# Scratch destinations of the ScalarE row-square pass in the token-major transpose and bf16-split stage

A Trainium2 kernel in raw Bass, reviewed for correctness before it was run.

## The reference

~~~python
import jax, jax.numpy as jnp
from jax import lax
import numpy as np
D_MODEL = 1024
BATCH = 1
SEQ = 256
DEPTH = 1
DEC_BATCH = 8
DEC_SEQ = 1
PAST_LEN = 2048
PAGE_SIZE = 128
N_META = 16
D_RNN = D_MODEL
N_GATE_BLOCKS = 16
GATE_BW = D_RNN // N_GATE_BLOCKS
CONV_W = 4
LRU_C = 8.0
N_HEADS = 16
HEAD_DIM = 64
N_KV = 2
GROUP = N_HEADS // N_KV
D_ATTN = N_HEADS * HEAD_DIM
D_KV = N_KV * HEAD_DIM
WINDOW = 128
BLOCK = 128
OFF_Q = D_RNN
OFF_K = OFF_Q + D_ATTN
OFF_V = OFF_K + D_KV
OFF_GR = OFF_V + D_KV
OFF_GA = OFF_GR + D_RNN
D_IN = OFF_GA + D_ATTN
D_MIX = D_RNN + D_ATTN
N_EXPERTS = 32
TOP_K = 4
D_FF = D_MODEL
SWIGLU_LIMIT = 7.0
SWIGLU_ALPHA = 1.702
MOE_BLOCK = 128
EPS = 1e-6
kernel_name = "hawk_swa_sink_moe_step"
def rmsnorm(x, g):
    xf = x.astype(jnp.float32)
    y = xf * lax.rsqrt(jnp.mean(xf * xf, axis=-1, keepdims=True) + EPS)
    return (y * g.astype(jnp.float32)).astype(x.dtype)
def alibi_slopes():
    return 2.0 ** (-8.0 * jnp.arange(1, N_HEADS + 1, dtype=jnp.float32) / N_HEADS)
def split_in(h, w_in):
    z = h @ w_in
    return (z[..., :OFF_Q], z[..., OFF_Q:OFF_K], z[..., OFF_K:OFF_V], z[..., OFF_V:OFF_GR], z[..., OFF_GR:OFF_GA], z[..., OFF_GA:D_IN])
def causal_conv(x_ext, w, b):
    T = x_ext.shape[1] - (CONV_W - 1)
    out = b
    for j in range(CONV_W):
        out = out + w[j] * x_ext[:, j:j + T]
    return out
def rg_lru(x, is_first, h0, w_rg, b_rg, w_ig, b_ig, lam):
    f32 = jnp.float32
    xf = x.astype(f32)
    xb = xf.reshape(xf.shape[:-1] + (N_GATE_BLOCKS, GATE_BW))
    r = jax.nn.sigmoid(jnp.einsum('btnc,ncd->btnd', xb, w_rg.astype(f32)).reshape(xf.shape) + b_rg.astype(f32))
    i = jax.nn.sigmoid(jnp.einsum('btnc,ncd->btnd', xb, w_ig.astype(f32)).reshape(xf.shape) + b_ig.astype(f32))
    log_a = -LRU_C * r * jax.nn.softplus(-lam.astype(f32))
    a = jnp.exp(log_a)
    mult = jnp.sqrt(-jnp.expm1(2.0 * log_a))
    mult = jnp.where(is_first[None, :, None], jnp.ones_like(mult), mult)
    b = mult * i * xf
    def step(h, inp):
        a_t, b_t = inp
        h_new = a_t * h + b_t
        return h_new, h_new
    h_last, hs = lax.scan(step, h0.astype(f32), (jnp.swapaxes(a, 0, 1), jnp.swapaxes(b, 0, 1)))
    return jnp.swapaxes(hs, 0, 1).astype(x.dtype), h_last
def window_attend(q, k, v, qpos, kpos, sinks):
    f32 = jnp.float32
    B, N, Q = q.shape[0], q.shape[1], q.shape[2]
    qg = q.reshape(B, N, Q, N_KV, GROUP, HEAD_DIM).astype(f32)
    s = jnp.einsum('bnqkgd,bnskd->bnkgqs', qg, k.astype(f32)) * (HEAD_DIM ** -0.5)
    dist = qpos[:, :, None] - kpos[:, None, :]
    mask = (kpos[:, None, :] >= 0) & (dist >= 0) & (dist < WINDOW)
    slopes = alibi_slopes().reshape(N_KV, GROUP)
    s = s - slopes[None, None, :, :, None, None] * dist.astype(f32)[None, :, None, None]
    s = jnp.where(mask[None, :, None, None], s, -jnp.inf)
    sink = jnp.broadcast_to(sinks.astype(f32).reshape(N_KV, GROUP)[None, None, :, :, None, None], s.shape[:-1] + (1,))
    p = jax.nn.softmax(jnp.concatenate([s, sink], axis=-1), axis=-1)[..., :-1]
    o = jnp.einsum('bnkgqs,bnskd->bnqkgd', p, v.astype(f32))
    return o.reshape(B, N, Q, D_ATTN).astype(q.dtype)
def to_blocks(t, pad_front, pad_end):
    tp = jnp.pad(t, ((0, 0), (pad_front, pad_end), (0, 0), (0, 0)))
    return tp.reshape((t.shape[0], -1, BLOCK) + tuple(t.shape[2:]))
def with_prev_block(tb):
    prev = jnp.concatenate([jnp.zeros_like(tb[:, :1]), tb[:, :-1]], axis=1)
    return jnp.concatenate([prev, tb], axis=2)
def merge_branches(y_rnn, y_attn, g_rnn, g_attn, w_out):
    m = jnp.concatenate([jax.nn.sigmoid(g_rnn) * y_rnn, jax.nn.sigmoid(g_attn) * y_attn], axis=-1)
    return m @ w_out
def moe(h, w_router, b_router, w_up, b_up, w_down, b_down):
    shp = h.shape
    t = h.reshape(-1, D_MODEL)
    T = t.shape[0]
    logits = (t @ w_router + b_router).astype(jnp.float32)
    top_v, top_i = lax.top_k(logits, TOP_K)
    wts = jax.nn.softmax(top_v, axis=-1)
    A = T * TOP_K
    flat_e = top_i.reshape(-1).astype(jnp.int32)
    flat_tok = jnp.arange(A, dtype=jnp.int32) // TOP_K
    flat_w = wts.reshape(-1)
    order = jnp.argsort(flat_e)
    e_sorted = flat_e[order]
    counts = jnp.zeros((N_EXPERTS,), jnp.int32).at[flat_e].add(1)
    padded = ((counts + (MOE_BLOCK - 1)) // MOE_BLOCK) * MOE_BLOCK
    ends = jnp.cumsum(padded).astype(jnp.int32)
    start_padded = ends - padded
    start_sorted = (jnp.cumsum(counts) - counts).astype(jnp.int32)
    rank = jnp.arange(A, dtype=jnp.int32) - start_sorted[e_sorted]
    dest = start_padded[e_sorted] + rank
    n_blk = -(-A // MOE_BLOCK) + N_EXPERTS
    n_rows = n_blk * MOE_BLOCK
    buf_tok = jnp.full((n_rows,), T, dtype=jnp.int32).at[dest].set(flat_tok[order])
    buf_w = jnp.zeros((n_rows,), jnp.float32).at[dest].set(flat_w[order])
    blk_start = jnp.arange(n_blk, dtype=jnp.int32) * MOE_BLOCK
    blk_expert = jnp.minimum(jnp.sum((ends[None, :] <= blk_start[:, None]).astype(jnp.int32), axis=1), N_EXPERTS - 1)
    t_pad = jnp.concatenate([t, jnp.zeros((1, D_MODEL), t.dtype)], axis=0)
    xin = t_pad[buf_tok].reshape(n_blk, MOE_BLOCK, D_MODEL)
    def run(args):
        xb, e = args
        z = xb @ w_up[e] + b_up[e]
        x_glu = jnp.minimum(z[:, ::2], SWIGLU_LIMIT)
        x_lin = jnp.clip(z[:, 1::2], -SWIGLU_LIMIT, SWIGLU_LIMIT)
        y = x_glu * jax.nn.sigmoid(SWIGLU_ALPHA * x_glu) * (x_lin + 1.0)
        return y @ w_down[e] + b_down[e]
    yb = lax.map(run, (xin, blk_expert)).reshape(n_rows, D_MODEL)
    out = jnp.zeros((T + 1, D_MODEL), jnp.float32).at[buf_tok].add(yb.astype(jnp.float32) * buf_w[:, None])[:T]
    return out.astype(h.dtype).reshape(shp)
def setup_inputs(seed: int = 0) -> dict:
    key = jax.random.key(seed)
    ks = jax.random.split(key, 28)
    f32 = jnp.float32
    def nrm(k, shape, scale):
        return jax.random.normal(k, shape, f32) * scale
    w_buf = min(WINDOW, PAST_LEN)
    a0 = jax.random.uniform(ks[15], (DEPTH, D_RNN), f32, 0.9, 0.999)
    return {
        "x_prompt": nrm(ks[0], (BATCH, SEQ, D_MODEL), 1.0),
        "x_sample": nrm(ks[1], (DEC_BATCH, DEC_SEQ, D_MODEL), 1.0),
        "cache_k": nrm(ks[2], (DEPTH, DEC_BATCH, w_buf, N_KV, HEAD_DIM), 1.0),
        "cache_v": nrm(ks[3], (DEPTH, DEC_BATCH, w_buf, N_KV, HEAD_DIM), 1.0),
        "state_conv": nrm(ks[4], (DEPTH, DEC_BATCH, CONV_W - 1, D_RNN), 1.0),
        "state_h": nrm(ks[5], (DEPTH, DEC_BATCH, D_RNN), 0.5),
        "meta_tokens": nrm(ks[6], (N_META, D_MODEL), 1.0),
        "norm_mix": 1.0 + nrm(ks[7], (DEPTH, D_MODEL), 0.02),
        "w_in": nrm(ks[8], (DEPTH, D_MODEL, D_IN), D_MODEL ** -0.5),
        "conv_w": nrm(ks[9], (DEPTH, CONV_W, D_RNN), CONV_W ** -0.5),
        "conv_b": nrm(ks[10], (DEPTH, D_RNN), 0.01),
        "w_rg": nrm(ks[11], (DEPTH, N_GATE_BLOCKS, GATE_BW, GATE_BW), GATE_BW ** -0.5),
        "b_rg": nrm(ks[12], (DEPTH, D_RNN), 0.01),
        "w_ig": nrm(ks[13], (DEPTH, N_GATE_BLOCKS, GATE_BW, GATE_BW), GATE_BW ** -0.5),
        "b_ig": nrm(ks[14], (DEPTH, D_RNN), 0.01),
        "lru_lambda": jnp.log(a0) - jnp.log1p(-a0),
        "attn_sinks": nrm(ks[16], (DEPTH, N_HEADS), 0.5),
        "w_out": nrm(ks[17], (DEPTH, D_MIX, D_MODEL), D_MIX ** -0.5),
        "norm_ffn": 1.0 + nrm(ks[18], (DEPTH, D_MODEL), 0.02),
        "w_router": nrm(ks[19], (DEPTH, D_MODEL, N_EXPERTS), D_MODEL ** -0.5),
        "b_router": nrm(ks[20], (DEPTH, N_EXPERTS), 0.01),
        "w_up": nrm(ks[21], (DEPTH, N_EXPERTS, D_MODEL, 2 * D_FF), D_MODEL ** -0.5),
        "b_up": nrm(ks[22], (DEPTH, N_EXPERTS, 2 * D_FF), 0.01),
        "w_down": nrm(ks[23], (DEPTH, N_EXPERTS, D_FF, D_MODEL), D_FF ** -0.5),
        "b_down": nrm(ks[24], (DEPTH, N_EXPERTS, D_MODEL), 0.01),
        "norm_final": 1.0 + nrm(ks[25], (D_MODEL,), 0.02),
    }
def reference(x_prompt, x_sample, cache_k, cache_v, state_conv, state_h, meta_tokens, norm_mix, w_in, conv_w, conv_b, w_rg, b_rg, w_ig, b_ig, lru_lambda, attn_sinks, w_out, norm_ffn, w_router, b_router, w_up, b_up, w_down, b_down, norm_final):
    B_p = x_prompt.shape[0]
    B_s, T_s = x_sample.shape[0], x_sample.shape[1]
    L = N_META + x_prompt.shape[1]
    xp = jnp.concatenate([jnp.broadcast_to(meta_tokens.astype(x_prompt.dtype)[None], (B_p, N_META, D_MODEL)), x_prompt], axis=1)
    xs = x_sample
    pad_front = (-N_META) % BLOCK
    pad_end = (-(pad_front + L)) % BLOCK
    Lp = pad_front + L + pad_end
    qpos_p = (jnp.arange(Lp, dtype=jnp.int32) - pad_front).reshape(Lp // BLOCK, BLOCK)
    kpos_p = jnp.concatenate([qpos_p - BLOCK, qpos_p], axis=1)
    first_p = jnp.arange(L, dtype=jnp.int32) == 0
    w_p = min(WINDOW, L)
    w_buf = cache_k.shape[2]
    qpos_s = (PAST_LEN + jnp.arange(T_s, dtype=jnp.int32))[None]
    kpos_s = jnp.concatenate([PAST_LEN - w_buf + jnp.arange(w_buf, dtype=jnp.int32), qpos_s[0]])[None]
    first_s = jnp.zeros((T_s,), dtype=bool)
    nk_p, nv_p, nc_p, nh_p = [], [], [], []
    nk_s, nv_s, nc_s, nh_s = [], [], [], []
    for l in range(DEPTH):
        h = rmsnorm(xp, norm_mix[l])
        xr, q, k, v, g_rnn, g_attn = split_in(h, w_in[l])
        conv_in = jnp.pad(xr, ((0, 0), (CONV_W - 1, 0), (0, 0)))
        y_rnn, h_last = rg_lru(causal_conv(conv_in, conv_w[l], conv_b[l]), first_p, jnp.zeros((B_p, D_RNN), jnp.float32), w_rg[l], b_rg[l], w_ig[l], b_ig[l], lru_lambda[l])
        k4 = k.reshape(B_p, L, N_KV, HEAD_DIM)
        v4 = v.reshape(B_p, L, N_KV, HEAD_DIM)
        qb = to_blocks(q.reshape(B_p, L, N_HEADS, HEAD_DIM), pad_front, pad_end)
        kw = with_prev_block(to_blocks(k4, pad_front, pad_end))
        vw = with_prev_block(to_blocks(v4, pad_front, pad_end))
        y_attn = window_attend(qb, kw, vw, qpos_p, kpos_p, attn_sinks[l]).reshape(B_p, Lp, D_ATTN)[:, pad_front:pad_front + L]
        xp = xp + merge_branches(y_rnn, y_attn, g_rnn, g_attn, w_out[l])
        xp = xp + moe(rmsnorm(xp, norm_ffn[l]), w_router[l], b_router[l], w_up[l], b_up[l], w_down[l], b_down[l])
        nk_p.append(k4[:, L - w_p:])
        nv_p.append(v4[:, L - w_p:])
        nc_p.append(conv_in[:, -(CONV_W - 1):])
        nh_p.append(h_last)
        h = rmsnorm(xs, norm_mix[l])
        xr, q, k, v, g_rnn, g_attn = split_in(h, w_in[l])
        conv_in = jnp.concatenate([state_conv[l].astype(xr.dtype), xr], axis=1)
        y_rnn, h_last = rg_lru(causal_conv(conv_in, conv_w[l], conv_b[l]), first_s, state_h[l], w_rg[l], b_rg[l], w_ig[l], b_ig[l], lru_lambda[l])
        k_all = jnp.concatenate([cache_k[l].astype(k.dtype), k.reshape(B_s, T_s, N_KV, HEAD_DIM)], axis=1)
        v_all = jnp.concatenate([cache_v[l].astype(v.dtype), v.reshape(B_s, T_s, N_KV, HEAD_DIM)], axis=1)
        y_attn = window_attend(q.reshape(B_s, 1, T_s, N_HEADS, HEAD_DIM), k_all[:, None], v_all[:, None], qpos_s, kpos_s, attn_sinks[l]).reshape(B_s, T_s, D_ATTN)
        xs = xs + merge_branches(y_rnn, y_attn, g_rnn, g_attn, w_out[l])
        xs = xs + moe(rmsnorm(xs, norm_ffn[l]), w_router[l], b_router[l], w_up[l], b_up[l], w_down[l], b_down[l])
        nk_s.append(k_all[:, -w_buf:])
        nv_s.append(v_all[:, -w_buf:])
        nc_s.append(conv_in[:, -(CONV_W - 1):])
        nh_s.append(h_last)
    y_prompt = rmsnorm(xp, norm_final)[:, N_META:]
    y_sample = rmsnorm(xs, norm_final)
    return (y_prompt, y_sample, jnp.stack(nk_p), jnp.stack(nv_p), jnp.stack(nc_p), jnp.stack(nh_p), jnp.stack(nk_s), jnp.stack(nv_s), jnp.stack(nc_s), jnp.stack(nh_s))
_drawn_inputs = setup_inputs
def setup_inputs(seed=0):
    import zlib
    import numpy as np
    out = dict(_drawn_inputs(seed))
    spreads = {}
    factors = {'b_rg': 25.01, 'b_ig': 12.166, 'b_up': 8.0, 'b_down': 8.0, 'norm_final': 7.877}
    for name, (base, spread) in spreads.items():
        noise = np.random.default_rng([zlib.crc32(name.encode()), seed]).standard_normal(out[name].shape)
        drawn = base * np.exp(spread * noise) if base else spread * noise
        out[name] = __import__('jax').numpy.asarray(drawn.astype(out[name].dtype))
    for name, factor in factors.items():
        out[name] = (out[name] * factor).astype(out[name].dtype)
    return out
~~~

## The kernel before

This version failed with a data race:

~~~text
RaceCondition: Single-core race (core 0)
WRITE(h_tok) without proper synchronization with prior op WRITE(h_tok) which is Activation instruction #180, but this WRITE is only synchronized with Activation instructions through #177.
Prior Instruction I-1057 : ACT Activation wait:S[h2_tr]>=1 out=[dt.bfloat16@h_tok_set+2048:[[6144, 128], [1, 128]], dt.float32@ss_set:[[24, 128], [1, 1]]] in=[dt.float32@bank2_set:[[512, 128], [1, 128]], 0, 1, 0] func=ActivationFunctionType.Square  update:S[squares]++1
Current Instruction I-1059 : ACT Activation out=[dt.bfloat16@h_tok_set+2048:[[6144, 72], [1, 128]], dt.float32@ss_set+16:[[24, 72], [1, 1]]] in=[dt.float32@bank2_set+256:[[512, 72], [1, 128]], 0, 1, 0] func=ActivationFunctionType.Square  update:S[squares]++1
~~~

Parts that the change does not touch are left out, as marked.

~~~python
from collections import namedtuple
from contextlib import ExitStack
import numpy as np
import concourse.bass as bass
from concourse import mybir
F32 = mybir.dt.float32
BF16 = mybir.dt.bfloat16
I32 = mybir.dt.int32
U32 = mybir.dt.uint32
ALU = mybir.AluOpType
ACT = mybir.ActivationFunctionType
AX = mybir.AxisListType
P = 128
D = 1024
KB = D // P
SEQ, N_META, B_S = 256, 16, 8
L = SEQ + N_META
T = L + B_S
TAIL = T - 2 * P
TAIL_P = L - 2 * P
TILES = ((0, P), (P, P), (2 * P, TAIL))
NT = SEQ + B_S
TRIO = 64 + B_S
CONV_W = 4
PAD = CONV_W - 1
N_HEADS, HEAD, N_KV = 16, 64, 2
GROUP = N_HEADS // N_KV
WINDOW = 128
OFF_Q, OFF_K = D, 2 * D
OFF_GR = OFF_K + 2 * N_KV * HEAD
OFF_GA = OFF_GR + D
E_N, TOP_K = 32, 4
LIMIT, ALPHA = 7.0, 1.702
EPS = 1e-6
LRU_C = 8.0
SLOPES = [2.0 ** (-8.0 * (h + 1) / N_HEADS) for h in range(N_HEADS)]
CAP = 64
PAIRS = E_N // 2
ROUNDS = -(-NT // CAP)
NB = 512
RING = 8
SLOT = 4096
UP_LOADS = KB
PAIR_LOADS = UP_LOADS + KB // 2
HALF = 8
BLOCK = 2048
COLS = 256
W_IN_ORDER = ([OFF_K] + [COLS * i for i in range(4)] + [OFF_Q + COLS * i for i in range(4)]
              + [OFF_GR + COLS * i for i in range(4)] + [OFF_GA + COLS * i for i in range(4)])
N_WIN, N_WOUT = len(W_IN_ORDER), D * 2 // P // 2
TRUNK = N_WIN + N_WOUT
BLK_XR, BLK_Q, BLK_GR, BLK_GA = 2, 2 + KB, 2 + 2 * KB, 2 + 3 * KB
ATT = BLK_Q + 5
C_ID, C_IOTA = 0, P
C_KEEP = P + CAP * ROUNDS
C_DQ = C_KEEP
C_D2 = C_DQ + 3 * P
KEYS2 = L - P
C_DD = C_D2 + KEYS2 + N_META
C_TRI = C_DD + P
C_TRIO = C_TRI + P
C_SEL = C_TRIO + TRIO
C_SL2 = C_SEL + E_N
C_SLD = C_SL2 + N_KV
C_OH2 = C_SLD + 1
C_OHD = C_OH2 + N_KV * N_HEADS
C_END = C_OHD + N_HEADS
MASKED = -1e30
# ... lines 69 to 90 left out
ORDER = (4, 5, 6, 7, 0, 1, 2, 3)
SPARES = (4, 9)
# ... lines 93 to 99 left out
SEMS = """
# ... lines 101 to 114 left out
def program(nc, c_in, vec_cols, x_cols, conv_states, h_states, gate_w, key_cols, cache_k, cache_v, state_conv, w_in,
# ... lines 116 to 119 left out
    with ctx:
        def sb(name, shape, dt=F32):
            return ctx.enter_context(nc.sbuf_tensor(name, shape, dt))
        s = namedtuple("Semaphores", SEMS)(*[ctx.enter_context(nc.semaphore(n)) for n in SEMS])
        ring_full = [ctx.enter_context(nc.semaphore(f"ring_full{i}")) for i in range(RING)]
        block_full = [ctx.enter_context(nc.semaphore(f"block_full{i}")) for i in range(HALF)]
        bank = [ctx.enter_context(nc.psum_tensor(f"bank{i}", [P, NB], F32)) for i in range(8)]
# ... lines 127 to 141 left out
        NRM, CW, CB, BR, BI, LAM, NFF = 0, 8, 40, 48, 56, 64, 72
# ... lines 143 to 145 left out
        stat = sb("stat", [P, 16])
        ss = sb("ss", [P, 3, KB])
        rp = sb("rp", [P, 3, 4], BF16)
        rt = sb("rt", [P, 2], BF16)
# ... lines 150 to 159 left out
        used = [0]
        def at(base, shape, dt=F32, parts=P):
            size = int(np.prod(shape)) * (2 if dt == BF16 else 4) // 4
            v = area[0:parts, base:base + size]
            used[0] = max(used[0], base + size)
            if dt != F32:
# ... lines 166 to 175 left out
        MOE = 7040
# ... lines 177 to 198 left out
        LG = E_N + TOP_K
# ... lines 200 to 225 left out
        norm_b, junk = extra0[:, 0, 0:D], extra1[:, 0, :]
        parts = h_tok[:, :, :].rearrange("p a d -> p (a d)").bitcast(BF16).rearrange("p (t i d) -> p t i d", t=2, i=3)
        gw = (gw0, gw1)
        upper = ring[:, RING // 2:RING, :].rearrange("p a b -> p (a b)")
# ... lines 230 to 252 left out
        BY_END = (2, 0, 1)
        LAST_ORDER = (0, 2, 4, 1, 3)
# ... lines 255 to 258 left out
        def _(eng):
# ... lines 260 to 335 left out
                            slot = ring_place(n)[0]
                            eng.wait_ge(s.ring_used, PAIR_LOADS * PAIRS * rnd + 2 * PAIR_LOADS * it + (n - RING + 1))
                            expert_dma(2 * it + n // PAIR_LOADS, n % PAIR_LOADS, ring[:, slot, :], ring_full[slot])
            for step, t in enumerate(BY_END):
                eng.wait_ge(s.y_final, step + 2)
                if t == 0:
                    eng.dma_start(y_prompt[0, 0:P, :], h_tok[:, 0, :]).then_inc(s.stored, 16)
                elif t == 1:
                    for half, cols in enumerate((slice(0, NB), slice(NB, D))):
                        eng.wait_ge(s.y_final, step + half + 2)
                        eng.dma_start(y_prompt[0, P:2 * P, cols], h_tok[:, 1, cols]).then_inc(s.stored, 16)
                else:
                    eng.wait_ge(s.y_final, 2)
                    for half in range(2):
                        eng.dma_start(y_sample[:, 0, NB * half:NB * (half + 1)], h_tok[64 * half:64 * half + B_S, 2, 0:NB])\
                           .then_inc(s.stored, 16)
            eng.wait_ge(s.stored, 16 * (5 + 5))
            eng.wait_ge(s.window_stored, 16 * 10)
        @block.gpsimd
        def _(eng):
            eng.memset(ones[:, :], 1.0).then_inc(s.zeroed, 1)
            eng.memset(ones_f, 1.0).then_inc(s.zeroed, 1)
            eng.memset(xr[:, :, 0:PAD], 0.0).then_inc(s.zeroed, 1)
            eng.memset(q_t[:, :, 0:N_META], 0.0).then_inc(s.zeroed, 1)
            eng.memset(m_t[:, 0:KB, 0:N_META], 0.0).then_inc(s.zeroed, 1)
            eng.memset(q2z[:, :, :], 0.0).then_inc(s.zeroed, 1)
            eng.memset(qdz[:, :, :], 0.0).then_inc(s.zeroed, 1)
            eng.memset(p_2[:, KEYS2:P + 32], 0.0).then_inc(s.zeroed, 1)
            eng.memset(xt[:, :, :], 0.0).then_inc(s.zeroed, 1)
            eng.memset(x_tail[:, :], 0.0).then_inc(s.zeroed, 1)
            for j in range(KB):
                eng.wait_ge(s.gate_evac, 3 * j + 3)
                eng.wait_ge(s.ix_ready, j)
                eng.tensor_tensor(b_t[:, j, :], b_t[:, j, :], xc[:, j, :], ALU.mult).then_inc(s.ix_ready, 1)
            eng.wait_ge(s.xr_ready, KB)
            eng.tensor_copy(conv_out[:, :, :], xr[:, :, L:PAD + T]).then_inc(s.conv_staged, 1)
            eng.wait_ge(s.ix_ready, KB)
            eng.wait_ge(s.lru_step, 2 * KB + 3)
            eng.tensor_copy(h_out[:, :, :], xc[:, :, L - 1:T]).then_inc(s.h_staged, 1)
            eng.wait_ge(s.gr_sig, 1)
            for g in range(KB // 2):
                r = slice(2 * g, 2 * g + 2)
                eng.tensor_tensor(m_t[:, r, N_META:T], g_r[:, r, N_META:T], xc[:, r, N_META:T], ALU.mult)\
                   .then_inc(s.rnn_gated, 1)
            for m in range(KB):
                cols = slice(P * m, P * (m + 1))
                for i in range(2):
                    eng.wait_ge(s.split_copy, 6 * m + 2 * i + 1)
                    if i:
                        eng.wait_ge(s.split_sub, 4 * m + 1)
                    eng.tensor_tensor(rs[:, :, :], rs[:, :, :] if i else x_tok[:, :, cols], parts[:, :, i, cols],
                                      ALU.subtract).then_inc(s.split_sub, 1)
                    r = slice(0, 64) if i == 0 else slice(0, 32)
                    eng.wait_ge(s.split_copy, 6 * m + 2 * i + 2)
                    eng.tensor_tensor(rs_tail[r, :], rs_tail[r, :], h_tail[r, cols], ALU.subtract).then_inc(s.split_sub, 1)
            eng.wait_ge(s.rstd_ready, 1)
            for i in range(3):
                eng.tensor_copy(rp[:, i, 0:3], rr[:, 0:3] if i else stat[:, 9:12]).then_inc(s.rp_step, 1)
                eng.wait_ge(s.rp_step, 3 * i + 1)
                r = slice(0, TRIO - (0, 8, 40)[i])
                eng.tensor_copy(rt[r, 0:1], rp[r, i, 2:3]).then_inc(s.rp_step, 1)
                eng.tensor_tensor(rr[:, 0:3], rr[:, 0:3] if i else stat[:, 9:12], rp[:, i, 0:3], ALU.subtract)\
                   .then_inc(s.rp_step, 1)
                eng.wait_ge(s.rp_step, 3 * i + 3)
        @block.scalar
        def _(eng):
            act = eng.activation
            eng.wait_ge(s.consts_set, 2)
            act(stat[:, 12:13], eps[:, :], ACT.Sqrt)
            eng.dma_start(keep[:, :], c_in[:, 0:C_KEEP]).then_inc(s.consts_loaded, 16)
            eng.wait_ge(s.rows_loaded, 16)
            for half, sem in enumerate((s.xa_loaded, s.xb_loaded)):
                eng.wait_ge(sem, 16)
                for k in range(KB // 2 * half, KB // 2 * (half + 1), 2):
                    act(xn[:, k, :], x_raw[:, k, :], ACT.Copy, scale=vec[:, NRM + k:NRM + k + 1]).then_inc(s.xn_a, 1)
            act(sq[:, 0:KB // 2, :], x_raw[:, 0:KB // 2, :], ACT.Square).then_inc(s.sq_done, 1)
            eng.wait_ge(s.sum_done, 1)
            act(rstd_b, bank[7][:, 0:T], ACT.Sqrt, bias=eps[:, :], scale=1.0 / D).then_inc(s.sum_root, 1)
            eng.wait_ge(s.sp_in, 1)
            act(sm[:, 8:16], sm[:, 0:8], ACT.Exp).then_inc(s.sp_exp, 1)
            def evac(n, dst, **kw):
                eng.wait_ge(s.proj_done, n + 1)
                return act(dst, proj_bank(n)[:, 0:dst.shape[-1]], kw.pop("func", ACT.Copy), **kw)
            def gate_evacs(j):
                eng.wait_ge(s.gate_done, 2 * j + 1)
                act(a_t[:, j, :], bank[4][:, 0:T], ACT.Sigmoid, bias=vec[:, BR + j:BR + j + 1]).then_inc(s.gate_evac, 1)
                eng.wait_ge(s.gate_done, 2 * j + 2)
                for h in range(2):
                    here, there = slice(64 * h, 64 * h + 64), slice(64 - 64 * h, 128 - 64 * h)
                    act(b_t[there, j, :], bank[5][here, 0:T], ACT.Sigmoid, bias=vec[here, BI + j:BI + j + 1])\
                        .then_inc(s.gate_evac, 1)
            eng.wait_ge(s.zeroed, 3)
            for j in range(KB):
                evac(BLK_XR + j, xr[:, j, PAD:PAD + T]).then_inc(s.xr_ready, 1)
                act(xc[:, j, :], proj_bank(BLK_XR + j)[:, 0:T], ACT.Identity, bias=vec[:, CB + j:CB + j + 1],
                    scale=vec[:, CW + 8 * PAD + j:CW + 8 * PAD + j + 1]).then_inc(s.proj_evac, 1)
                if j == 2:
                    for kv in range(N_KV):
                        eng.wait_ge(s.kd_tr, kv + 1)
                        act(kd[:, kv, :], bank[6 + kv][:, 0:T], ACT.Copy).then_inc(s.kd_ready, 1)
                if j >= 1:
                    gate_evacs(j - 1)
            eng.dma_start(new_conv_s, state_conv[0, :, 1:PAD, :]).then_inc(s.stored, 16)
            for cache, new in ((cache_k, new_k_s), (cache_v, new_v_s)):
                eng.dma_start(new[0, :, 0:WINDOW - 1], cache[0, :, 1:WINDOW]).then_inc(s.stored, 16)
            def attention_exp(j):
                for p in range(2):
                    col = 16 * (j % 2) + 8 * p
                    h = 2 * j + p
                    eng.wait_ge(s.negmax, h + 1)
                    act(sm[:, col + 4:col + 6], sm[:, col + 2:col + 4], ACT.Exp, bias=sinks[:, h:h + 1])\
                        .then_inc(s.sink_exp, 1)
                    buf = probs[:, 2 * (j % 2) + p, :]
                    for i, (lo, hi) in enumerate(((0, P), (P, 3 * P))):
                        act(buf[:, lo:hi], buf[:, lo:hi], ACT.Exp, bias=sm[:, col + 2 + i:col + 3 + i],
                            accum_out=sm[:, col + i:col + i + 1]).then_inc(s.exp_done, 1)
            def extra_exp(n, buf, width):
                col = 32 + 6 * n
                eng.wait_ge(s.x_negmax, n + 1)
                act(sm[:, col + 2:col + 3], sm[:, col + 1:col + 2], ACT.Exp, bias=snk[:, n:n + 1])\
                    .then_inc(s.x_sink_exp, 1)
                act(buf[:, 0:width], buf[:, 0:width], ACT.Exp, bias=sm[:, col + 1:col + 2],
                    accum_out=sm[:, col:col + 1]).then_inc(s.x_exp, 1)
            for n in range(BLK_Q, 2 * N_WIN):
                st, j = n - ATT, (n - BLK_Q) % KB
                if n < BLK_GR:
                    evac(n, q_t[:, j, N_META:T], scale=HEAD ** -0.5).then_inc(s.proj_evac, 1)
                elif n < BLK_GA:
                    if j == 0:
                        eng.wait_ge(s.drive_ready, 1)
                    evac(n, g_r[:, j, N_META:T]).then_inc(s.proj_evac, 1)
                else:
                    if j == 0:
                        eng.wait_ge(s.conv_staged, 1)
                        eng.wait_ge(s.conv_ready, KB)
                        eng.dma_start(conv_cols, conv_out[:, :, :]).then_inc(s.stored, 16)
                    evac(n, g_a[:, j, N_META:T], func=ACT.Copy if j < KB // 2 else ACT.Sigmoid).then_inc(s.proj_evac, 1)
                if n == BLK_Q:
                    gate_evacs(KB - 1)
                elif n < BLK_Q + 3:
                    if n == BLK_Q + 1:
                        eng.wait_ge(s.gate_evac, 3 * KB)
                        eng.wait_ge(s.kc_ready, 1)
                    for i in range(4 * (j - 1), 4 * (j - 1) + 4):
                        act(tanh_t[:, i, :], a_t[:, i, :], ACT.Tanh, scale=decay[:, i:i + 1]).then_inc(s.tanh_ready, 1)
                        eng.wait_ge(s.tanh_ready, i + 1)
                        act(a_t[:, i, :], a_t[:, i, :], ACT.Exp, scale=decay[:, KB + i:KB + i + 1]).then_inc(s.decay_ready, 1)
                if n == BLK_Q + 3:
                    eng.wait_ge(s.var_ready, KB)
                    act(tanh_t[:, :, :], tanh_t[:, :, :], ACT.Sqrt).then_inc(s.mult_ready, 1)
                if st > 0 and st % 2 == 1 and st <= 2 * KB + 1:
                    if st >= 3:
                        eng.wait_ge(s.pt_done, 2 * (st // 2 - 1) + 1)
                        if st >= 5:
                            eng.wait_ge(s.pv_done, st // 2 - 1)
                        act(pt[:, 0, :], bank[6][:, 0:3 * P], ACT.Copy).then_inc(s.pt_evac_a, 1)
                    if st < 2 * KB:
                        attention_exp(st // 2)
                if st >= 4 and st % 2 == 0 and st <= 2 * KB + 2:
                    jj = (st - 4) // 2
                    eng.wait_ge(s.pv_done, jj + 1)
                    act(m_t[:, KB + jj, 0:2 * P], bank[5][:, 0:2 * P], ACT.Copy).then_inc(s.pv_evac, 1)
                if st == 2 * KB:
                    act(g_r[:, :, N_META:T], g_r[:, :, N_META:T], ACT.Sigmoid).then_inc(s.gr_sig, 1)
                    eng.wait_ge(s.proj_evac, BLK_GA + KB // 2 - 2)
                    act(g_a[:, 0:KB // 2, N_META:T], g_a[:, 0:KB // 2, N_META:T], ACT.Sigmoid).then_inc(s.ga_sig, 1)
                if st == 9:
                    extra_exp(0, p_rows[0], KEYS2)
                    extra_exp(1, p_rows[1], KEYS2)
                if st == 11:
                    extra_exp(2, p_d, P)
                if st == 14:
                    eng.wait_ge(s.q2_p_tr, 1)
                    eng.wait_ge(s.d_p_tr, 1)
                    act(pt_2[:, 0:2, :].rearrange("p a b -> p (a b)"), bank[4][:, P:3 * P], ACT.Copy)\
                        .then_inc(s.q2_p_ready, 1)
                    for kv in range(N_KV):
                        act(pt_2[0:TAIL_P, 2 + kv, :], bank[4][32 * kv:32 * kv + TAIL_P, 3 * P:4 * P], ACT.Copy)\
                            .then_inc(s.q2_p_ready, 1)
                    act(pt_d[:, :], bank[4][:, 0:P], ACT.Copy).then_inc(s.d_p_ready, 1)
                if st == 15:
                    eng.wait_ge(s.d_pv_done, 1)
                    for kv in range(N_KV):
                        out = bank[4][64 * kv:64 * kv + 64, 0:KB * B_S].rearrange("q (b i p) -> q p i b", b=B_S, p=2)
                        for p in range(2):
                            act(m_t[64 * p:64 * p + 64, KB + 4 * kv:KB + 4 * kv + 4, L:T], out[:, p], ACT.Copy)\
                                .then_inc(s.d_pv_ready, 1)
                if st == 16:
                    eng.wait_ge(s.q2_pv_done, 1)
                    act(m_t[:, KB:2 * KB, 2 * P:L], bank[4][:, 0:KB * 16].rearrange("p (j q) -> p j q", j=KB), ACT.Copy)\
                        .then_inc(s.q2_pv_ready, 1)
            act(stat[:, 13:14], eps[:, :], ACT.Sqrt)
            eng.wait_ge(s.h_staged, 1)
            eng.dma_start(h_cols, h_out[:, :, :]).then_inc(s.stored, 16)
            eng.wait_ge(s.zeroed, 10)
            for m in range(KB):
                tb, cols, half = bank[2 + m % 2], slice(P * m, P * (m + 1)), m // (KB // 2)
                eng.wait_ge(s.h2_tr, m + 1)
                for t in range(3):
                    n = P if t < 2 else TRIO
                    act(parts[0:n, t % 2, 2, cols], tb[0:n, P * t:P * (t + 1)], ACT.Square, accum_out=ss[0:n, t, m:m + 1])\
                        .then_inc(s.squares, 1)
                both = tb[:, 0:2 * P].rearrange("p (t c) -> p t c", t=2)
                act(x_tok[:, :, cols], both, ACT.Copy)
                if m == KB - 1:
                    eng.wait_ge(s.sumsq, 1)
                    act(stat[:, 6:9], stat[:, 0:3], ACT.Sqrt, bias=eps[:, :], scale=1.0 / D).then_inc(s.root, 1)
                act(parts[:, :, 0, cols], both, ACT.Copy).then_inc(s.split_copy, 1)
                act(rs_tail[0:TRIO, :], tb[0:TRIO, 2 * P:3 * P], ACT.Copy)
                act(x_tail[64 * half:64 * half + B_S, P * (m % 4):P * (m % 4 + 1)],
                    tb[64 * half:64 * half + B_S, 2 * P:3 * P], ACT.Copy)
                act(h_tail[0:TRIO, cols], tb[0:TRIO, 2 * P:3 * P], ACT.Copy).then_inc(s.split_copy, 1)
                for i in range(1, 3):
                    eng.wait_ge(s.split_sub, 4 * m + 2 * i - 1)
                    act(parts[:, :, i, cols], rs[:, :, :], ACT.Copy).then_inc(s.split_copy, 1)
                    eng.wait_ge(s.split_sub, 4 * m + 2 * i)
                    r = slice(0, 64) if i == 1 else slice(0, 32)
                    act(h_tail[r, cols], rs_tail[r, :], ACT.Copy).then_inc(s.split_copy, 1)
            for t in range(3):
                n = P if t < 2 else TRIO
                eng.wait_ge(s.negtop, 1)
                act(ex[0:n, t, :], lg[0:n, t, 0:E_N], ACT.Exp, bias=ntop[0:n, t:t + 1]).then_inc(s.top_exp, 1)
            def yd_copy(q):
                eng.wait_ge(s.combine_done, 5 * q)
                for c in range(2):
                    if c == 0:
                        eng.wait_ge(s.down_done, q + 1)
                    else:
                        eng.wait_ge(s.ring_used, PAIR_LOADS * q + PAIR_LOADS)
                    act(yd[:, NB * c:NB * (c + 1)], bank[4 + c][:, :], ACT.Copy).then_inc(s.yd_ready, 1)
            def sigmoid(q, n):
                eng.wait_ge(s.glu_ready, 4 * q + (n + 1))
                if n < 2:
                    eng.wait_ge(s.y_ready, 4 * q)
                else:
                    eng.wait_ge(s.y_ready, 4 * q + (n - 1))
                act(sig[:, n % 2, :], glu[:, n % 2, :], ACT.Sigmoid, scale=ALPHA).then_inc(s.sig_ready, 1)
            def rrow_copy(q):
                eng.wait_ge(s.rrow_done, q + 1)
                act(rrow, bank[5][:, 0:P], ACT.Copy).then_inc(s.rrow_ready, 1)
            def xe_copy(q, half):
                eng.wait_ge(s.gather_done, 2 * q + (half + 1))
                for i in range(4):
                    j = 4 * half + i
                    ins = act(xe[:, j, :], bank[6 + half][:, P * i:P * (i + 1)], ACT.Copy, scale=vec[:, NFF + j:NFF + j + 1])
                ins.then_inc(s.xt_ready, 1)
            def gwt_copy(q):
                eng.wait_ge(s.gwt_tr, q + 1)
                eng.wait_ge(s.combine_done, 5 * q)
                act(gw_t[:, 0:NT], bank[4][:, 0:NT], ACT.Copy).then_inc(s.gwt_ready, 1)
            def yt_copy(q):
                for half in range(2):
                    eng.wait_ge(s.ytr_done, 2 * q + (half + 1))
                    act(y_t[:, 4 * half:4 * half + 4, :].rearrange("p a b -> p (a b)"), bank[6 + half][:, :], ACT.Copy)\
                        .then_inc(s.yt_ready, 1)
            def pair(q, gather_next):
                sigmoid(q, 0)
                sigmoid(q, 1)
                if gather_next:
                    rrow_copy(q + 1)
                    xe_copy(q + 1, 0)
                sigmoid(q, 2)
                sigmoid(q, 3)
                if gather_next:
                    xe_copy(q + 1, 1)
                gwt_copy(q)
                yt_copy(q)
                yd_copy(q)
            rrow_copy(0)
            pair(0, True)
            pair(1, True)
            with eng.Fori(1, PAIRS // 2 - 1) as it:
                pair(2 * it, True)
                pair(2 * it + 1, True)
            pair(PAIRS - 2, True)
            pair(PAIRS - 1, False)
            more = eng.value_load(flag[0:1, 0:1], min_val=0, max_val=1)
            with eng.If(more > 0):
                with eng.Fori(PAIRS // 2, PAIRS // 2 * ROUNDS) as it:
                    for u in range(2):
                        rrow_copy(2 * it + u)
                        xe_copy(2 * it + u, 0)
                        xe_copy(2 * it + u, 1)
                        pair(2 * it + u, False)
                eng.wait_ge(s.added, 5 * PAIRS * ROUNDS)
            act(stat[:, 14:15], eps[:, :], ACT.Sqrt)
            for step, t in enumerate(BY_END):
                n = P if t < 2 else TRIO
                eng.wait_ge(s.added, 5 * (PAIRS - 1) + step + 3)
                x = x_tok[:, t, :] if t < 2 else x_tail[0:n, :]
                act(junk[0:n, D * t:D * t + x.shape[-1]], x, ACT.Square, accum_out=stat[0:n, t:t + 1]).then_inc(s.squares, 1)
                if t == 2:
                    eng.wait_ge(s.sumsq, 4)
                else:
                    eng.wait_ge(s.squares, 3 * KB + step + 1)
                act(stat[0:n, 6 + t:7 + t], stat[0:n, t:t + 1], ACT.Sqrt, bias=eps[0:n, :], scale=1.0 / D).then_inc(s.root, 1)
        @block.tensor
        def _(eng):
            mm = eng.matmul
            def keep_warm(n, b):
                for _ in range(n):
                    mm(b[:, :], ones[:, :], ones[:, 0:1].to_broadcast([P, NB]), start=True, stop=True)
            eng.wait_ge(s.zeroed, 1)
            keep_warm(22, bank[7])
            def norm_sum():
                eng.wait_ge(s.sq_add, 3)
                eng.wait_ge(s.zeroed, 2)
                mm(bank[7][:, 0:T], ones_f, ssum, start=True, stop=True).then_inc(s.sum_done, 1)
                eng.wait_ge(s.consts_loaded, 16)
            def scores(j):
                eng.wait_ge(s.proj_evac, BLK_Q + j - 1)
                eng.wait_ge(s.zeroed, 4)
                eng.wait_ge(s.kd_ready, 2)
                eng.wait_ge(s.biased, 2 * j)
                kv = j // 4
                for lo, n in ((0, P), (P, 2 * P)):
                    for p in range(2):
                        h = slice(64 * p, 64 * p + 64)
                        m = mm(bank[2 + p][:, lo:lo + n], q_t[h, j, lo:lo + P], kd[h, kv, 0:n], start=True, stop=True)
                m.then_inc(s.score_done, 1)
            def p_transposes(j):
                eng.wait_ge(s.pt_evac_a, j)
                eng.wait_ge(s.pt_evac_v, j)
                for p in range(2):
                    eng.wait_ge(s.p_scaled, 2 * (2 * j + p) + 2)
                    for c in range(3):
                        tr = eng.transpose(bank[6 + p][:, P * c:P * (c + 1)], probs[:, 2 * (j % 2) + p, P * c:P * (c + 1)],
                                           ident)
                    tr.then_inc(s.pt_done, 1)
            def pv(j):
                eng.wait_ge(s.pt_evac_a, j + 1)
                eng.wait_ge(s.pt_evac_v, j + 1)
                eng.wait_ge(s.pv_evac, j)
                v = slice(64 * (j // 4), 64 * (j // 4) + 64)
                for p in range(2):
                    mm(bank[5][64 * p:64 * p + 64, 0:2 * P], vt[:, 0, v], pt[:, p, 0:2 * P], start=True, stop=False)
                for p in range(2):
                    m = mm(bank[5][64 * p:64 * p + 64, P:2 * P], vt[:, 1, v], pt[:, p, 2 * P:3 * P], start=False, stop=True)
                m.then_inc(s.pv_done, 1)
            def after_kv():
                eng.wait_ge(s.kv_evac, 2)
                for i in range(2):
                    for t, (lo, n) in enumerate(TILES):
                        tr = eng.transpose(bank[6 + i][0:n, P * t:P * (t + 1)], kv_t[:, i, lo:lo + n], ident)
                    tr.then_inc(s.kv_tr, 1)
            def keys_major():
                eng.wait_ge(s.kvtok_ready, 6)
                for kv in range(N_KV):
                    for t, (lo, n) in enumerate(TILES):
                        tr = eng.transpose(bank[6 + kv][:, lo:lo + n], kt4[0:n, t, P * kv:P * (kv + 1)], ident[0:n, 0:n])
                    tr.then_inc(s.kd_tr, 1)
            def gates(j):
                eng.wait_ge(s.conv_ready, j + 1)
                eng.wait_ge(s.wgate_loaded, 16)
                if j:
                    eng.wait_ge(s.gate_evac, 3 * j)
                for g in range(2):
                    for h in range(2):
                        c, half = h if g == 0 else 1 - h, slice(64 * h, 64 * h + 64)
                        m = mm(bank[4 + g][64 * c:64 * c + 64, 0:T], wg[half, g, j, :], xc[half, j, :],
                               start=True, stop=True, tile_position=(64 * h, 64 * c))
                    m.then_inc(s.gate_done, 1)
            def sample_scores():
                eng.wait_ge(s.qd_ready, 4)
                eng.wait_ge(s.kc_ready, 1)
                qd = qdz.rearrange("p k (g b) -> p k g b", g=GROUP)
                for b in range(B_S):
                    m = mm(bank[4][:, N_HEADS * b:N_HEADS * (b + 1)], kc_t[:, b, :], qd[:, :, :, b], start=True, stop=True)
                m.then_inc(s.dsc_done, 1)
            def last_scores():
                eng.wait_ge(s.q2_ready, 4)
                for kv in range(N_KV):
                    o = P + KEYS2 * kv
                    for lo, n, at_col in ((P, P, TAIL_P * kv), (2 * P, TAIL_P, P * (1 - kv))):
                        mm(bank[4][:, o + at_col:o + at_col + n], q2z[:, kv, :], kd[:, kv, lo:lo + n],
                           start=True, stop=True)
            def sample_rows():
                eng.wait_ge(s.dsc_ready, 1)
                eng.wait_ge(s.x_biased, 2)
                eng.transpose(bank[4][:, 0:P], s_t, ident).then_inc(s.dst_done, 1)
            def sample_p():
                eng.wait_ge(s.x_scaled, 3)
                eng.transpose(bank[4][:, 0:P], p_d, ident).then_inc(s.d_p_tr, 1)
            def last_p():
                eng.wait_ge(s.x_scaled, 2)
                for kv in range(N_KV):
                    eng.transpose(bank[4][:, P * (1 + kv):P * (2 + kv)], p_rows[kv][:, TAIL_P * kv:TAIL_P * kv + P], ident)
                eng.wait_ge(s.zeroed, 8)
                tr = eng.transpose(bank[4][0:64, 3 * P:4 * P], p_2[:, P:P + 64], ident)
                tr.then_inc(s.q2_p_tr, 1)
            def sample_pv():
                eng.wait_ge(s.d_p_ready, 1)
                eng.wait_ge(s.q2_p_ready, 3)
                eng.wait_ge(s.newkv_loaded, 16)
                for b in range(B_S):
                    for kv in range(N_KV):
                        m = mm(bank[4][64 * kv:64 * kv + 64, GROUP * b:GROUP * (b + 1)], vc[:, b, HEAD * kv:HEAD * (kv + 1)],
                               pt_d[:, N_HEADS * b + GROUP * kv:N_HEADS * b + GROUP * (kv + 1)], start=True, stop=True)
                m.then_inc(s.d_pv_done, 1)
            def last_pv():
                eng.wait_ge(s.d_pv_ready, 4)
# ... lines 737 to 803 left out
            def token_rows(m):
# ... lines 805 to 807 left out
                else:
                    eng.wait_ge(s.split_copy, 6 * (m - 2) + 2)
                tb = bank[2 + m % 2]
                for t in range(2):
                    eng.transpose(tb[:, P * t:P * (t + 1)], x_res[:, m, P * t:P * (t + 1)], ident)
                eng.transpose(tb[0:TRIO, 2 * P:3 * P], xt[:, m % 2, 0:TRIO], ident).then_inc(s.h2_tr, 1)
            def logits(m):
                if m == 0:
# ... lines 816 to 859 left out
            def gather(q, combined, blocks):
# ... lines 861 to 864 left out
                for j in blocks:
                    out = bank[6 + j // 4][:, P * (j % 4):P * (j % 4 + 1)]
                    mm(out, h_tail[0:TRIO, P * j:P * (j + 1)], g_oh[0:TRIO, 2, :], start=True, stop=False)
                    for t in range(2):
                        for i in range(3):
                            m = mm(out, parts[:, t, i, P * j:P * (j + 1)], g_oh[:, t, :], start=False,
                                   stop=(t == 1 and i == 2))
                return m
# ... lines 873 to 998 left out
        def _(eng):
            eng.memset(stat[:, :], 1.0).then_inc(s.consts_set, 1)
            eng.memset(eps[:, :], EPS).then_inc(s.consts_set, 1)
            eng.memset(ss[:, :, :], 1.0)
            eng.wait_ge(s.rows_loaded, 16)
            for half, sem in enumerate((s.xa_loaded, s.xb_loaded)):
# ... lines 1005 to 1246 left out
            eng.wait_ge(s.squares, 3 * KB)
            eng.tensor_reduce(stat[:, 0:3], ss[:, :, :], AX.X, ALU.add).then_inc(s.sumsq, 1)
            eng.wait_ge(s.root, 1)
            eng.reciprocal(stat[:, 9:12], stat[:, 6:9]).then_inc(s.rstd_ready, 1)
# ... lines 1251 to 1391 left out
            for step, t in enumerate(BY_END):
# ... lines 1393 to 1402 left out
                else:
                    for cols in ((slice(0, NB), slice(NB, D)) if step == 2 else (slice(0, D),)):
                        eng.scalar_tensor_tensor(out=h_tok[:, t, cols], in0=x_tok[:, t, cols],
                                                 scalar=stat[:, 9 + t:10 + t], in1=norm_b[:, cols],
                                                 op0=ALU.mult, op1=ALU.mult).then_inc(s.y_final, 1)
INPUTS = ["cache_k", "cache_v", "state_conv", "w_in", "attn_sinks",
          "w_out", "w_router", "b_router", "w_up", "b_up", "w_down", "b_down", "norm_final"]
OUTPUTS = [("y_prompt", (1, SEQ, D)), ("y_sample", (B_S, 1, D)),
# ... lines 1411 to 1426 left out
def kernel(**inputs):
# ... lines 1428 to 1445 left out
    args = [nc.dram_tensor(n, a.shape, mybir.dt.from_np(a.dtype), kind="ExternalInput").ap() for n, a in arrays.items()]
    args += [nc.dram_tensor("out_" + n, shape, F32, kind="ExternalOutput").ap() for n, shape in OUTPUTS]
# ... lines 1448 to 1456 left out
~~~

## The change

For each 128-column block of the residual stream, ScalarE reads the transposed rows from PSUM and takes sums of squares for the second RMS norm with `accum_out`. The elementwise squares are not needed, so they go into parts of the `parts` buffer that the later bf16 split overwrites. The edit gives the tail tile its own scratch slot, piece 1 of token tile 0, so the three Square instructions of a block write three separate regions. The split into three bf16 pieces then fills all pieces with their real values.

~~~diff
--- before.py
+++ after.py
@@ -532,9 +532,9 @@
                 tb, cols, half = bank[2 + m % 2], slice(P * m, P * (m + 1)), m // (KB // 2)
                 eng.wait_ge(s.h2_tr, m + 1)
                 for t in range(3):
                     n = P if t < 2 else TRIO
-                    act(parts[0:n, t % 2, 2, cols], tb[0:n, P * t:P * (t + 1)], ACT.Square, accum_out=ss[0:n, t, m:m + 1])\
+                    act(parts[0:n, t % 2, 2 - t // 2, cols], tb[0:n, P * t:P * (t + 1)], ACT.Square, accum_out=ss[0:n, t, m:m + 1])\
                         .then_inc(s.squares, 1)
                 both = tb[:, 0:2 * P].rearrange("p (t c) -> p t c", t=2)
                 act(x_tok[:, :, cols], both, ACT.Copy)
                 if m == KB - 1:
~~~

## The check

The check is the build for the chip, then a run in the instruction-level simulator with its race detector on. The run must end, and the outputs must be finite and agree with the reference within bounds. The ways it can end:

A. it passes
B. a data race: two accesses to the same memory (SBUF, PSUM or DRAM) that nothing orders, a PSUM bank conflict among them
C. a semaphore race: a wait that different increments can meet, or an increment or clear that is not ordered with a wait and can change what the wait sees
D. deadlock or hang: instructions wait on each other for ever, whether the build finds the cycle, the simulator stops, or the run times out
E. NaN or inf turns up in an output or on the way
F. wrong values: finite, but they differ from the reference by more than the check allows
G. a read of memory that was never written or still holds another tile's data, or an access out of bounds
H. the build refuses the kernel: no space, an operand or instruction that the hardware rules do not allow, or a check of the builder such as low-precision accumulation
I. the chip stops the program with an error

## The review, before the run

**Square destinations.** A row of `parts` has 6144 bf16 elements, and its offset is 3072·t + 1024·i + 128·m.
- t=0 writes `parts[0:128, 0, 2, cols]`, from 2048+128m.
- t=1 writes `parts[0:128, 1, 2, cols]`, from 5120+128m.
- t=2 now writes `parts[0:72, 0, 1, cols]`, from 1024+128m. `2 - t // 2` is 2, 2, 1.

The three regions are disjoint within a block, and `cols` separates blocks. The reported pair, both at +2048, no longer overlaps.

**New slot against later writers.** Piece 1 is next written by `act(parts[:, :, i, cols], rs[:, :, :], ACT.Copy)` at i=1.
- That write waits for `split_sub` ≥ 4m+1.
- GpSimd posts this only after `split_copy` ≥ 6m+1.
- The increment to 6m+1 sits on `act(parts[:, :, 0, cols], both, ...)`, issued after all three Squares.

The race report counts ScalarE instructions "through #177", so ordering against a later ScalarE instruction covers the earlier ones. The second write is therefore ordered. It covers all 128 partitions, so no junk survives.

Piece 2 at i=2 waits for `split_sub` ≥ 4m+3, which follows `split_copy` 6m+3. It is ordered too.

**Readers of piece 1.** GpSimd reads it for i=1 after `split_copy` ≥ 6m+3, which is the real piece-1 copy. `gather` reads the same region much later, in the expert phase.

**Counts.**
- `split_copy` rises 6 per block and `split_sub` rises 4. The waits at 6m+1 to 6m+4 and 4m+1 to 4m+4 match in order.
- `squares` reaches 3·8 = 24 before VectorE's `wait_ge(s.squares, 3 * KB)`. ScalarE waits for `sumsq` at m=7 only after issuing its last three Squares, so this pair makes no cycle.
- In the final norm `squares` goes to 25, 26, 27. The waits 3·KB+step+1 agree.

**PSUM.** ScalarE reads `tb` after `h2_tr` ≥ m+1. The next `token_rows` on that bank waits for `split_copy` ≥ 6(m-2)+2. That is the `h_tail` copy, the last read of `tb` in the block. Blocks alternate between banks 2 and 3.

**Neighbouring buffers.**
- `rs` is rewritten by GpSimd only after ScalarE's copy of it has counted.
- `rs_tail` is rewritten by ScalarE in the next block after it waited for `split_sub` 4m+4.
- The shrinking `h_tail` overwrites (72, 64 and 32 rows) each pass through a GpSimd round trip.
- `x_tail` and `xt` are zeroed before `zeroed` ≥ 10.

**Uninitialised reads.** `ss` is set to 1.0, so rows 72 to 127 of the tail column are finite in the full reduce. The discarded squares are never read.

**Numerics.** `accum_out` is fp32 and the bf16 output is scratch. The Trainium skill page on ScalarE activation tables says that the accumulator adds the fp32 results, so the narrow output does not coarsen the sum.

**Build.** Dtype, rank and partition range are those of the version that already built and ran to this point. Only an in-range index differs.

**Least trusted place.** Piece 1 of `h_tok` is now first written before the GpSimd handshake rather than after it. An earlier user of `h_tok[:, 0, 512:1024]` in the omitted code, ordered only through `split_sub`, would race. Piece 0 in the neighbouring columns was already written under the same waits, which makes this unlikely. Everything after the first block's Squares is also untested by the earlier run: the `sumsq` ≥ 4 wait depends on three further increments in omitted VectorE code.

Chances: A 0.80, B 0.09, C 0.01, D 0.03, E 0.01, F 0.03, G 0.01, H 0.01, I 0.01.

Forecast: A.

## The result

The version failed with a data race.

~~~text
RaceCondition: Single-core race (core 0)
WRITE(area) without proper synchronization with prior op READ(area) which is Activation instruction #191, but this WRITE is only synchronized with Activation instructions through #189.
Prior Instruction I-1072 : ACT Activation wait:S[split_sub]>=4 out=[dt.bfloat16@h_tail_set:[[1024, 32], [1, 128]]] in=[dt.float32@area_set+7296:[[15232, 32], [1, 128]], 0, 1, 0] func=ActivationFunctionType.Copy  update:S[split_copy]++1
Current Instruction I-1079 : ACT Activation out=[dt.float32@area_set+7296:[[15232, 72], [1, 128]]] in=[dt.float32@bank3_set+256:[[512, 72], [1, 128]], 0, 1, 0] func=ActivationFunctionType.Copy 
~~~

## The repair

A later version passed the same check. Against the failing version:

~~~diff
--- before.py
+++ after.py
@@ -535,18 +535,20 @@
                     n = P if t < 2 else TRIO
                     act(parts[0:n, t % 2, 2 - t // 2, cols], tb[0:n, P * t:P * (t + 1)], ACT.Square, accum_out=ss[0:n, t, m:m + 1])\
                         .then_inc(s.squares, 1)
                 both = tb[:, 0:2 * P].rearrange("p (t c) -> p t c", t=2)
                 act(x_tok[:, :, cols], both, ACT.Copy)
                 if m == KB - 1:
                     eng.wait_ge(s.sumsq, 1)
                     act(stat[:, 6:9], stat[:, 0:3], ACT.Sqrt, bias=eps[:, :], scale=1.0 / D).then_inc(s.root, 1)
                 act(parts[:, :, 0, cols], both, ACT.Copy).then_inc(s.split_copy, 1)
+                if m:
+                    eng.wait_ge(s.split_copy, 6 * m)
                 act(rs_tail[0:TRIO, :], tb[0:TRIO, 2 * P:3 * P], ACT.Copy)
                 act(x_tail[64 * half:64 * half + B_S, P * (m % 4):P * (m % 4 + 1)],
                     tb[64 * half:64 * half + B_S, 2 * P:3 * P], ACT.Copy)
                 act(h_tail[0:TRIO, cols], tb[0:TRIO, 2 * P:3 * P], ACT.Copy).then_inc(s.split_copy, 1)
                 for i in range(1, 3):
                     eng.wait_ge(s.split_sub, 4 * m + 2 * i - 1)
                     act(parts[:, :, i, cols], rs[:, :, :], ACT.Copy).then_inc(s.split_copy, 1)
                     eng.wait_ge(s.split_sub, 4 * m + 2 * i)
                     r = slice(0, 64) if i == 1 else slice(0, 32)
~~~

## Why

**The fault.** `rs_tail` is a single buffer that every block uses again. In block m its accesses are:
- ScalarE writes it: `act(rs_tail[0:TRIO, :], tb[0:TRIO, 2 * P:3 * P], ACT.Copy)`.
- GpSimd subtracts into it at i=0, and ScalarE reads it at i=1 for `act(h_tail[r, cols], rs_tail[r, :], ACT.Copy)`.
- GpSimd subtracts into it at i=1, and ScalarE reads it at i=2 with the same line.

The next access is ScalarE's write in block m+1. Its last predecessor is therefore ScalarE's own read. For block 0 the report shows that no wait on the way to the write covers that read, and the checker does not credit program order between two such ScalarE accesses.

**The numbers.** The earlier report ties #180, I-1057, to the first Square of block 0 (`S[h2_tr]>=1`). Counting on in code order:
- #180 to #182 are the Squares.
- #183 is the `x_tok` copy.
- #184 is piece 0 and sets `split_copy` to 1.
- #185 is `rs_tail` and #186 is `x_tail`.
- #187 is `h_tail` (2).
- #188 is piece 1 (3) and #189 is `h_tail` (4).
- #190 is piece 2 (5) and #191 is `h_tail` (6).

#191 is the read with `wait:S[split_sub]>=4`, as the tool prints.

If each `wait_ge` takes one I-number, although the tool prints the wait on the activation that follows it, I-1072 is #191. I-1073 is then the wait on `h2_tr`, I-1074 to I-1076 are the Squares of block 1, I-1077 and I-1078 are the next two copies, and I-1079 is the `rs_tail` write of block 1. Its input in `bank3` agrees.

"Through #189" follows from the handshake. ScalarE's latest `split_sub` wait is for 4. GpSimd made that fourth increment after `eng.wait_ge(s.split_copy, 6 * m + 2 * i + 2)`, which is 4 for m=0, i=1. The fourth `split_copy` increment is #189. By the report, no wait on ScalarE's way to the write covers the fifth and sixth, #190 and #191.

For m ≥ 2, the `split_copy` wait shown in `token_rows` is for `6 * (m - 2) + 2`, so by the lines shown `h2_tr` does not close the gap either, and it recurs in later blocks. In the last block `eng.wait_ge(s.sumsq, 1)` stands before the write and may close it, since the sum waits for all 24 Squares. The run stopped at the first report.

**Origin.** The lines concerned are the same before the change. The new Square destination removed the report it was aimed at: this run passed the three Squares of block 0 and those of block 1. It uncovered the next race further down the queue.

**The repair.** `eng.wait_ge(s.split_copy, 6 * m)` under `if m:` stands directly before the `rs_tail` write. Six increments per block make 6m the count that the last `h_tail` copy of block m-1 supplies. The write then starts only after that read has completed.

The wait follows the piece-0 copy, which makes increment 6m+1. It relies on ScalarE completing in order, as the GpSimd waits on the same semaphore already do. It cannot block for ever, because all 6m increments belong to earlier instructions of the same queue.

It is a real ordering and so a cure. Both added lines belong to it, and the diff holds nothing else.

**Not settled.** The earliest block that would fail if block 1 alone were repaired was not run. The wait in `token_rows` for m < 2 is left out. The report shows only that it gave no order past #189.

## On a chip

Harm on a chip is unlikely but not excluded by anything shown. The Trainium skill's PSUM page calls the ScalarE queue strict FIFO, and by the count above five other activations stand between the read and the write that overtakes it in the checker's model. The same-engine staleness measured in the skill pages concerns reads after writes, and no page measures this write-after-read.

## The review in hindsight

The step that went wrong is "`rs_tail` is rewritten by ScalarE in the next block after it waited for `split_sub` 4m+4." The wait is real, but it orders the rewrite only behind GpSimd's last write and what GpSimd had waited for, ScalarE's work up to `split_copy` 6m+4. The last access is ScalarE's own i=2 read, and that wait stands in front of the read, so it says nothing about the read being finished. The rest was left to program order.

The first race report had already ruled that out, since it objected to two ScalarE instructions two numbers apart. The review used its "through #177" wording yet did not apply the rule to same-engine reuse across blocks.

A list of the accesses to `rs_tail` with their `split_copy` values would have shown it. The last read is increment 6m+6, while in the lines shown, the `sumsq` wait in the last block apart, the highest count that returns to ScalarE before the next write is 6m+4, through GpSimd. The review even quoted the `token_rows` wait, 6(m-2)+2, which is lower still.

The check of the changed line itself held: the Square destinations did become disjoint, and the run got past them. The place named as least trusted, piece 1 of `h_tok`, was not where it failed, though the same paragraph noted that everything after the first block's Squares was untested. B received 0.09.

## What to carry to other kernels

When a race detector stops at its first report, a change that cures that report says nothing about the code behind it, so check the rest of the loop body by the same rule. For every scratch buffer reused across trips, find the last access by each engine, including reads by the engine that will write it next, and look for a wait that cannot be met before that access has completed. A handshake with another engine covers only that engine's own work and what it waited for, and the final step after the last round trip is often left outside it.
